# A change to a kernel

A Trainium2 kernel in raw Bass. Each change is traced through the code before it is run; then its result is given, and at the end why.

## The inputs

From the reference program:

~~~python
D_MODEL = 1024
BATCH = 1
SEQ = 512
DEPTH = 1
ATT_HEADS = 8
ATT_HD = 64
ATT_W = ATT_HEADS * ATT_HD
IDX_HEADS = 4
IDX_HD = 64
TOPK_MAX = 256
QBLOCK = 128
GLA_HEADS = 4
GLA_DK = 64
GLA_DV = 128
GLA_W = GLA_HEADS * GLA_DV
GLA_GATE_RANK = 16
GLA_TAU = 16.0
GLA_CHUNK = 64
ROPE_THETA = 500000.0
ROT_DIM = ATT_HD // 4
NORM_EPS = 1e-6
NEG = -1e30
PROJ_SIZES = (
    ATT_W, ATT_W, ATT_W,
    IDX_HEADS * IDX_HD,
    IDX_HD,
    IDX_HEADS,
    ATT_W,
    GLA_HEADS * GLA_DK,
    GLA_HEADS * GLA_DK,
    GLA_W,
    GLA_GATE_RANK,
    GLA_W,
)
PROJ_TOTAL = sum(PROJ_SIZES)
kernel_name = "hymba_dsa_gla_sandwich_block"
_drawn_inputs = setup_inputs
def setup_inputs(seed: int = 0) -> dict:
    key = jax.random.key(seed)
    ks = jax.random.split(key, 9)
    x = jax.random.normal(ks[0], (BATCH, SEQ, D_MODEL), jnp.float32)
    positions = jnp.broadcast_to(jnp.arange(SEQ, dtype=jnp.int32)[None, :], (BATCH, SEQ))
    w_in = jax.random.normal(ks[1], (D_MODEL, PROJ_TOTAL), jnp.float32) * D_MODEL ** -0.5
    w_gla_gate_up = jax.random.normal(ks[2], (GLA_GATE_RANK, GLA_HEADS * GLA_DK), jnp.float32) * GLA_GATE_RANK ** -0.5
    b_gla_gate = 0.01 * jax.random.normal(ks[3], (GLA_HEADS * GLA_DK,), jnp.float32)
    gla_norm_w = 1.0 + 0.02 * jax.random.normal(ks[4], (GLA_DV,), jnp.float32)
    w_out = jax.random.normal(ks[5], (ATT_W + GLA_W, D_MODEL), jnp.float32) * (ATT_W + GLA_W) ** -0.5
    pre_norm_w = 1.0 + 0.02 * jax.random.normal(ks[6], (D_MODEL,), jnp.float32)
    post_norm_w = 1.0 + 0.02 * jax.random.normal(ks[7], (D_MODEL,), jnp.float32)
    return {"x": x, "positions": positions, "w_in": w_in, "w_gla_gate_up": w_gla_gate_up,
            "b_gla_gate": b_gla_gate, "gla_norm_w": gla_norm_w, "w_out": w_out,
            "pre_norm_w": pre_norm_w, "post_norm_w": post_norm_w}
def setup_inputs(seed=0):
    import zlib
    import numpy as np
    out = dict(_drawn_inputs(seed))
    spreads = {}
    factors = {'b_gla_gate': 8.0, 'gla_norm_w': 4.109, 'post_norm_w': 4.057}
    for name, (base, spread) in spreads.items():
        noise = np.random.default_rng([zlib.crc32(name.encode()), seed]).standard_normal(out[name].shape)
        drawn = base * np.exp(spread * noise) if base else spread * noise
        out[name] = __import__('jax').numpy.asarray(drawn.astype(out[name].dtype))
    for name, factor in factors.items():
        out[name] = (out[name] * factor).astype(out[name].dtype)
    return out
~~~

## The kernel

This version passes the check below. Parts that the changes do not touch are left out, as marked.

~~~python
from contextlib import ExitStack
import concourse.bass as bass
from concourse import mybir
P = 128
SEQ, D_MODEL = 512, 1024
TILES = SEQ // P
KT = D_MODEL // P
ATT_HEADS, ATT_HD = 8, 64
IDX_HEADS, IDX_HD = 4, 64
GLA_HEADS, GLA_DK, GLA_DV, GATE_RANK = 4, 64, 128, 16
ATT_W, GLA_W = ATT_HEADS * ATT_HD, GLA_HEADS * GLA_DV
HALF = ATT_HD // 4 // 2
# ... lines 13 to 17 left out
LEVELS = 7
# ... lines 19 to 28 left out
CHUNKS = [
# ... lines 30 to 38 left out
C_IDX, C_GQK, C_AQ, C_AK, C_AV, C_AGATE, C_GV, C_GGATE = range(8)
NC = len(CHUNKS)
# ... lines 41 to 43 left out
IDENT, CUM, REV, CAUSAL, FREQ, NCONST = 0, 128, 256, 384, 512, 520
GENERAL = [4, 5, 6]
GENERAL_LATE = [4, 5, 6, 0, 1]
OUT_BANKS = [2, 3]
# ... lines 48 to 50 left out
def units(tiles):
    return [(t, h) for t in tiles for h in range(ATT_HEADS)]
def schedule():
    groups = [(c, half, t) for c in range(NC) for half in range(2) for t in range(TILES)]
    fill = {g: [] for g in groups}
    def at(c, half, t, *steps):
        fill[(c, half, t)].extend(steps)
    for t in range(TILES):
        at(C_IDX + 1, 0, t // 2, ("idxT", t))
        at(C_IDX + 1, 1, t // 2, ("gz", t))
        at(C_GQK + 1, 0, t, ("rowT", C_GQK, t), ("cum", t))
        at(C_AQ + 1, 0, t, ("rowT", C_AQ, t))
        at(C_AK + 1, 0, t, ("rowT", C_AK, t))
        at(C_GV + 1, 0, t, ("kv", t))
# ... lines 65 to 71 stand in the diff
        at(*groups[first + n], step)
# ... lines 73 to 127 stand in the diff
    def take(key, bank):
        jobs[key] = (bank, used[bank])
        used[bank] += 1
    late = False
    for s in plan:
        if s[0] == "proj" and s[2] == 0:
            take(("proj", s[1], s[3]), s[3])
        elif s[0] in ("xT", "idxT", "score", "gz", "rowT", "cum", "pairs", "kv", "qk", "pT", "mixT"):
            if s[0] == "kv" and s[1] == TILES - 1:
                continue
            banks = GENERAL_LATE if late else GENERAL
            take(s, banks[ring % len(banks)])
            ring += 1
        elif s[0] == "glaout":
            banks = GENERAL_LATE if late else GENERAL
            for odd in range(2):
                take((*s, odd), banks[ring % len(banks)])
                ring += 1
# ... lines 146 to 156 stand in the diff
                 consts, level_masks, out):
    plan = schedule()
    jobs = psum_jobs(plan)
    UNITS = [s[1:] for s in plan if s[0] == "qk"]
    unit_no = {u: n for n, u in enumerate(UNITS)}
    PAIRS = [s[1:] for s in plan if s[0] == "pairs"]
    x_v = x.rearrange("b (t p) d -> (b t) p d", p=P)
    out_v = out.rearrange("b (t p) d -> (b t) p d", p=P)
    w_in_v = w_in.rearrange("(p k) n -> p k n", k=KT)
    w_out_v = w_out.rearrange("(p k) n -> p k n", k=KT)
    with ExitStack() as ctx:
        place = [(nc.sbuf_base + 63) // 32 * 32]
        def put(name, shape, dt=F32, offset=None):
# ... lines 170 to 172 left out
            at = place[0] if offset is None else offset
# ... lines 174 to 176 left out
        def sb(name, shape, dt=F32, offset=None):
            return put(name, shape, dt, offset)[0]
        def sem(name):
            return ctx.enter_context(nc.semaphore(name))
        cst = sb("cst", [P, NCONST])
        lvl = sb("lvl", [P, LEVELS, P], U8)
# ... lines 183 to 191 left out
        ssq = sb("ssq", [P, 4, TILES])
# ... lines 193 to 200 left out
        oss = sb("oss", [P, 5, TILES])
        pwr = sb("pwr", [P, 1])
        xm = sb("xm", [P, TILES, D_MODEL])
        hT_hi = sb("hT_hi", [P, KT, SEQ], F32R)
        hT_lo = sb("hT_lo", [P, KT, SEQ], F32R)
        w_hi = sb("w_hi", [P, 2, KT // 2, 512], F32R)
        w_lo = sb("w_lo", [P, 2, KT // 2, 512], F32R)
        raw = sb("raw", [P, 2, KT // 2, 512])
        aqT = sb("aqT", [P, 4, SEQ])
# ... lines 210 to 216 stand in the diff
        bT = sb("bT", [P, 2, SEQ], offset=idx_at + 8192)
        qi = sb("qi", [P, 2, SEQ], offset=idx_at + 12288)
        yout = sb("yout", [P, 2, D_MODEL], offset=idx_at)
        xre = sb("xre", [P, 2, D_MODEL], offset=idx_at + 8192)
        work, work_at = put("work", [P, 1152])
# ... lines 222 to 228 stand in the diff
        og = sb("og", [P, 2, 512], offset=lg_at)
        Pb, p_at = put("Pb", [P, 2, 512])
        lgt = sb("lgt", [P, TILES, 256], offset=p_at)
        pTb, pt_at = put("pTb", [P, 2, 512])
        rel = sb("rel", [P, 2, 512], offset=pt_at)
# ... lines 234 to 253 stand in the diff
        def raw_value(n):
            pieces = [len(CHUNKS[m // 2]) if m < 2 * NC else 1 for m in range(n % 2, n + 1, 2)]
            return 16 * sum(pieces)
        def wait_full(eng, key):
            b, n = jobs[key]
            eng.wait_ge(full[b], n + 1)
            return bank[b]
        def is_free(eng, key):
            b, n = jobs[key]
            if n > 0:
                eng.wait_ge(moved[b], n)
            return bank[b]
        def wait_moved(eng, key):
            b, n = jobs[key]
            eng.wait_ge(moved[b], n + 1)
        def half_done(eng, n):
            c, half = divmod(n, 2)
            if half == 0:
                eng.wait_ge(s["t_half"], c + 1)
            else:
                wait_full(eng, ("proj", c, TILES - 1))
# ... lines 275 to 280 left out
        def filled(key):
            return full[jobs[key][0]]
        def emptied(key):
            return moved[jobs[key][0]]
# ... lines 285 to 288 left out
        def _(sp):
            def load_weights(n):
                if n >= 2:
                    if n - 2 < 2 * NC:
                        sp.wait_ge(s["a_whi"], n - 1)
                        sp.wait_ge(s["v_wlo"], n - 1)
                    else:
                        sp.wait_ge(s["a_wo"], 2 * (n - 1 - 2 * NC))
                        sp.wait_ge(s["v_wo"], 2 * (n - 1 - 2 * NC))
                if n < 2 * NC:
                    c, half = divmod(n, 2)
                    col = 0
                    for first, width in CHUNKS[c]:
                        sp.dma_start(raw[:, n % 2, :, col:col + width],
                                     w_in_v[:, half * KT // 2:(half + 1) * KT // 2, first:first + width]
                                     ).then_inc(d_raw[n % 2], 16)
                        col += width
                else:
                    j = n - 2 * NC
                    sp.dma_start(raw[:, n % 2, :, :].rearrange("p k n -> p (k n)"),
# ... lines 309 to 320 stand in the diff
            sp.wait_ge(s["v_bias"], TILES - 1)
            sp.dma_start(postw[:, :], post_norm_w.partition_broadcast(P)).then_inc(d_post, 16)
            wait_moved(sp, ("glaout", TILES - 1, 1))
            for t in range(2):
                sp.dma_start(xre[:, t % 2, :], x_v[t]).then_inc(d_xre[t % 2], 16)
            for t in range(TILES):
                for n in range(2):
                    cols = slice(512 * n, 512 * (n + 1))
                    sp.wait_ge(s["v_y"], 2 * t + n + 1)
                    sp.dma_start(out_v[t][:, cols], yout[:, t % 2, cols]).then_inc(d_out[t % 2], 16)
                if t + 2 < TILES:
                    sp.dma_start(xre[:, t % 2, :], x_v[t + 2]).then_inc(d_xre[t % 2], 16)
            for n in range(2):
                sp.wait_ge(d_out[n], 16 * TILES)
        @block.tensor
        def _(pe):
            def xT(t, g):
# ... lines 338 to 344 stand in the diff
                    last = nc.tensor.transpose(b[:, P * j:P * (j + 1)], xm[:, t, k::KT], ident())
                last.then_inc(filled(("xT", t, g)), 1)
            def proj(c, half, t):
                n, w = 2 * c + half, WIDTH[c]
                b = bank[t]
                if t == 0:
# ... lines 351 to 357 stand in the diff
                    k = half * (KT // 2) + j
                    h_hi, h_lo = (a[:, k, P * t:P * (t + 1)] for a in (hT_hi, hT_lo))
                    v_hi, v_lo = (a[:, n % 2, j, 0:w] for a in (w_hi, w_lo))
                    nc.tensor.matmul(b[:, 0:w], h_hi, v_hi, start=(k == 0), stop=False)
                    nc.tensor.matmul(b[:, 0:w], h_hi, v_lo, start=False, stop=False)
                    last = nc.tensor.matmul(b[:, 0:w], h_lo, v_hi, start=False, stop=(k == KT - 1))
                if half == 1:
                    last.then_inc(full[t], 1)
                if half == 0 and t == TILES - 1:
                    last.then_inc(s["t_half"], 1)
            def idxT_(t):
                pe.wait_ge(s["g_rope"], t + 1)
                b = is_free(pe, ("idxT", t))
                for j in range(4):
                    last = nc.tensor.transpose(b[:, P * j:P * (j + 1)], idxrow[:, t, P * j:P * (j + 1)], ident())
                last.then_inc(filled(("idxT", t)), 1)
            def score(t, h):
# ... lines 375 to 378 left out
                lo = 64 * (h % 2)
                nc.tensor.matmul(b[:, 0:n], idxT[lo:lo + 64, h // 2, P * t:P * (t + 1)], idxT[lo:lo + 64, 2, 0:n],
                                 start=True, stop=True).then_inc(filled(("score", t, h)), 1)
            def gz(t):
                wait_moved(pe, ("idxT", t))
                if t == 0:
                    pe.wait_ge(d_small, 48)
                b = is_free(pe, ("gz", t))
                nc.tensor.matmul(b[:, 0:256], idxT[0:GATE_RANK, 3, P * t:P * (t + 1)], wup[:, :],
                                 start=True, stop=True).then_inc(filled(("gz", t)), 1)
            def rowT(c, t):
                src = row if c != C_GQK else grow
                if c == C_GQK:
                    wait_moved(pe, ("proj", c, t))
                else:
                    pe.wait_ge(s["g_rope"], TILES * (1 + (C_AQ, C_AK).index(c)) + t + 1)
                b = is_free(pe, ("rowT", c, t))
                for j in range(4):
                    last = nc.tensor.transpose(b[:, P * j:P * (j + 1)], src[:, t, P * j:P * (j + 1)], ident())
# ... lines 398 to 403 stand in the diff
                                     start=True, stop=True)
                nc.tensor.matmul(b[:, 256:512], cst[:, REV:REV + P], lg[:, t, :],
                                 start=True, stop=True).then_inc(filled(("cum", t)), 1)
            def pairs(lev, odd):
                key = ("pairs", lev, odd)
                pe.wait_ge(s["v_X"], 2 * (lev + 1))
                b = is_free(pe, key)
                for n in range(GLA_HEADS // 2 * TILES):
                    g, t = divmod(n, TILES)
                    x = X[64 * odd:64 * odd + 64, lev % 2, g, P * t:P * (t + 1)]
                    for part in range(1 if lev == 0 else 2):
                        a, c = (0, 64) if lev == 0 else (64 * part, 64 * part)
                        last = nc.tensor.matmul(b[64 * part:64 * part + 64, 64 * n:64 * (n + 1)],
                                                x[:, a:a + 64], x[:, c:c + 64], start=True, stop=True)
                last.then_inc(filled(key), 1)
            def kv(t):
# ... lines 420 to 422 left out
                wait_moved(pe, ("proj", C_GV, t))
                b = is_free(pe, ("kv", t))
                for h in range(GLA_HEADS):
                    lo = 64 * (h % 2)
                    last = nc.tensor.matmul(b[lo:lo + 64, P * (h // 2):P * (h // 2 + 1)],
# ... lines 428 to 430 left out
            def glaout(t):
# ... lines 432 to 437 left out
                for odd in range(2):
                    key = ("glaout", t, odd)
                    b = is_free(pe, key)
                    for h in range(odd, GLA_HEADS, 2):
                        lo, o = 64 * odd, b[:, P * (h // 2):P * (h // 2 + 1)]
                        last = nc.tensor.matmul(o, AT[:, h, t, :], gv[:, t, P * h:P * (h + 1)],
                                                start=True, stop=(t == 0))
                        if t > 0:
                            last = nc.tensor.matmul(o, qi[lo:lo + 64, h // 2, P * t:P * (t + 1)],
                                                    S[lo:lo + 64, t - 1, h // 2, :], start=False, stop=True)
                    last.then_inc(filled(key), 1)
            def qk_(t, h):
                n, lo = (t + 1) * P, 64 * (h % 2)
# ... lines 451 to 453 left out
                nc.tensor.matmul(b[:, 0:n], aqT[lo:lo + 64, h // 2, P * t:P * (t + 1)], akT[lo:lo + 64, h // 2, 0:n],
                                 start=True, stop=True).then_inc(filled(("qk", t, h)), 1)
            def pT(t, h):
# ... lines 457 to 459 left out
                for j in range(t + 1):
                    last = nc.tensor.transpose(b[:, P * j:P * (j + 1)], Pb[:, u % 2, P * j:P * (j + 1)], ident())
                last.then_inc(filled(("pT", t, h)), 1)
            def pv(t, h):
                u = unit_no[(t, h)]
                wait_moved(pe, ("pT", t, h))
                if h == 0:
                    wait_moved(pe, ("proj", C_AV, t))
                    is_free(pe, ("att", t))
                b = bank[O_BANK]
                for j in range(t + 1):
                    last = nc.tensor.matmul(b[:, 64 * h:64 * (h + 1)], pTb[:, u % 2, P * j:P * (j + 1)],
                                            av[:, j, 64 * h:64 * (h + 1)], start=(j == 0), stop=(j == t))
                if h == ATT_HEADS - 1:
                    last.then_inc(full[O_BANK], 1)
                else:
                    last.then_inc(s["t_pv"], 1)
            def mixT(t, g):
                pe.wait_ge(s["v_am"], t + 1)
                pe.wait_ge(s["v_gm"], GLA_HEADS * (t + 1))
                b = is_free(pe, ("mixT", t, g))
# ... lines 481 to 504 stand in the diff
            for step in plan:
                if step[0] in parts:
                    parts[step[0]](*step[1:])
        @block.scalar
        def _(act):
            act.dma_start(prew[:, :], pre_norm_w.rearrange("(p k) -> p k", k=KT)).then_inc(d_prew, 16)
            act.dma_start(pos[:, :], positions).then_inc(d_pos, 16)
            act.dma_start(wup[:, :], w_up).then_inc(d_small, 16)
            act.dma_start(bgate[:, :], b_gate.partition_broadcast(P)).then_inc(d_small, 16)
            act.dma_start(glaw[:, :], gla_norm_w.partition_broadcast(P)).then_inc(d_small, 16)
            def angles():
                act.wait_ge(s["v_ang"], 9)
# ... lines 517 to 521 left out
            def prep(n):
# ... lines 523 to 526 left out
                nc.scalar.activation(w_hi[:, n % 2, :, 0:w], raw[:, n % 2, :, 0:w], ACT.Copy).then_inc(s["a_whi"], 1)
            def xT(t, g):
                j = 2 * t + g
                wait_moved(act, ("xT", t, g))
                nc.scalar.activation(hT_hi[:, 4 * g:4 * g + 4, P * t:P * (t + 1)],
                                     row[:, j % 4, :].rearrange("p (k n) -> p k n", k=4),
                                     ACT.Copy).then_inc(s["a_hTh"], 1)
            def ssq_(t):
# ... lines 535 to 537 left out
                nc.scalar.activation(E[:, :, :].rearrange("p a b -> p (a b)"), xm[:, t, :], ACT.Square,
                                     accum_out=ssq[:, 0, t:t + 1]).then_inc(s["a_ssq"], 1)
            def evac(c, t):
# ... lines 541 to 581 left out
            def cum(t):
# ... lines 583 to 586 left out
                nc.scalar.activation(lg[:, t, :], b[:, 256:512], ACT.Exp, scale=1 / 16).then_inc(emptied(key), 1)
            def rowT(c, t):
                key = ("rowT", c, t)
                b = wait_full(act, key)[:, :].rearrange("p (k n) -> p k n", k=4)
                if c == C_GQK:
                    nc.scalar.activation(gqkT[:, 0:2, P * t:P * (t + 1)], b[:, 0:2, :], ACT.Copy, scale=GLA_DK ** -0.5)
                    nc.scalar.activation(gqkT[:, 2:4, P * t:P * (t + 1)], b[:, 2:4, :], ACT.Copy)\
                        .then_inc(emptied(key), 1)
                else:
                    dst = aqT if c == C_AQ else akT
                    nc.scalar.activation(dst[:, :, P * t:P * (t + 1)], b, ACT.Copy).then_inc(emptied(key), 1)
            def exp_level(lev):
                half = P // 2 >> lev
                e = E[:, :, :].rearrange("p g (n i) -> p (g n) i", i=2 * half)
                act.wait_ge(s["v_D"], lev + 1)
                nc.scalar.activation(e[:, :, 0:half], e[:, :, 0:half], ACT.Exp, scale=-1 / 16).then_inc(s["a_E"], 1)
# ... lines 603 to 608 stand in the diff
                exp_level(0)
            def level(lev):
                if lev + 1 < LEVELS:
                    exp_level(lev + 1)
            def pairs(lev, odd):
                if lev > 0:
                    return
                key = ("pairs", lev, odd)
                b = wait_full(act, key)
                act.wait_ge(s["g_init"], 4)
                nc.scalar.activation(AT[0:64, odd::2, :, 64:128],
                                     b[0:64, :].rearrange("p (g t n) -> p g t n", g=GLA_HEADS // 2, t=TILES),
                                     ACT.Copy).then_inc(emptied(key), 1)
            def qk_(t, h):
                u, n = unit_no[(t, h)], (t + 1) * P
                wait_moved(act, ("qk", t, h))
                nc.scalar.activation(Pb[:, u % 2, 0:n], Pb[:, u % 2, 0:n], ACT.Exp, bias=nmax[:, u:u + 1], scale=-1.0,
                                     accum_out=psums[:, u:u + 1]).then_inc(s["a_p"], 1)
            def pT(t, h):
# ... lines 628 to 633 left out
                nc.scalar.activation(pTb[:, u % 2, 0:n], b[:, 0:n], ACT.Copy).then_inc(emptied(key), 1)
            def glaout(t):
                wait_moved(act, ("glaout", t, 0))
                wait_moved(act, ("glaout", t, 1))
                for h in range(GLA_HEADS):
                    if GLA_HEADS * t + h > 0:
                        act.wait_ge(s["a_gsq"], GLA_HEADS * t + h)
                    nc.scalar.activation(E[:, 0, 0:P], og[:, t % 2, P * h:P * (h + 1)], ACT.Square,
                                         accum_out=gss[:, 0, GLA_HEADS * t + h:GLA_HEADS * t + h + 1])\
                        .then_inc(s["a_gsq"], 1)
# ... lines 644 to 650 stand in the diff
                nc.scalar.activation(w_hi[:, k // 4, k % 4:k % 4 + 2, :], src[:, :, 512:1024], ACT.Copy)\
# ... lines 652 to 668 stand in the diff
            for step in plan:
                if step[0] in parts:
                    parts[step[0]](*step[1:])
        @block.vector
        def _(dve):
            V = nc.vector
            def angles():
                a, turns, r, c = (ang[:, n, :, :] for n in range(4))
                magic = 1.5 * 2.0 ** 23
                steps = [
# ... lines 679 to 686 left out
                    lambda: V.tensor_scalar(r, r, PI_BELOW, -PI_BELOW, ALU.min, ALU.max),
                    lambda: V.scalar_tensor_tensor(c, r, -1.0, r, ALU.mult, ALU.min),
                    lambda: V.tensor_scalar(c, c, PI / 2, None, ALU.add),
                ]
                dve.wait_ge(d_pos, 16)
                dve.wait_ge(d_cst, 16)
                for n, step in enumerate(steps):
# ... lines 694 to 718 stand in the diff
                V.tensor_tensor(w_lo[:, n % 2, :, 0:w], raw[:, n % 2, :, 0:w], w_hi[:, n % 2, :, 0:w].bitcast(F32),
                                ALU.subtract).then_inc(s["v_wlo"], 1)
            def evac(c, t):
                if c not in (C_AGATE, C_GGATE):
                    return
                o = 0 if c == C_AGATE else ATT_W
                wait_moved(dve, ("proj", c, t))
                g = xm[:, t, o:o + 512]
                V.scalar_tensor_tensor(g, th[:, :], 1.0, g, ALU.add, ALU.mult).then_inc(s["v_gate"], 1)
            def cand(t):
                at = sum((u + 1) * P for u in range(1, t))
                return work[:, at:at + (t + 1) * P]
            def bias_of(t):
                if t == 0:
                    return cst[:, CAUSAL:CAUSAL + P]
                at = sum((u + 1) * P for u in range(1, t))
                return bias[:, at:at + (t + 1) * P]
            def score(t, h):
# ... lines 737 to 739 left out
                if h == 0:
                    V.tensor_scalar(dst, rel[:, i % 2, 0:n], wt, None, ALU.mult).then_inc(s["v_score"], 1)
                    return
                dve.wait_ge(s["v_score"], 5 * (t - 1) + h)
                V.scalar_tensor_tensor(dst, rel[:, i % 2, 0:n], wt, dst, ALU.mult, ALU.add).then_inc(s["v_score"], 1)
# ... lines 745 to 747 left out
                    V.tensor_tensor(dst, dst, cst[:, CAUSAL:CAUSAL + P], ALU.add).then_inc(s["v_score"], 1)
# ... lines 749 to 759 left out
                    V.tensor_scalar(bias_of(t), cand(t), TAKEN, NEG, ALU.is_gt, ALU.mult).then_inc(s["v_bias"], 1)
# ... lines 761 to 770 left out
            def qkdiag():
# ... lines 772 to 774 left out
                V.tensor_tensor(prod, grow[:, :, 0:256], grow[:, :, 256:512], ALU.mult).then_inc(s["v_qk"], 1)
# ... lines 776 to 779 left out
                V.tensor_scalar(qkd[:, 1, :], qkd[:, 0, :], GLA_DK ** -0.5, None, ALU.mult).then_inc(s["v_qk"], 1)
# ... lines 781 to 792 left out
            def qinter():
                wait_moved(dve, ("rowT", C_GQK, TILES - 1))
                dve.wait_ge(s["a_dec"], 2)
                V.tensor_tensor(qi[:, :, :], gqkT[:, 0:2, :], E[:, :, :], ALU.mult).then_inc(s["v_qi"], 1)
                diff(0)
            def level(lev):
# ... lines 799 to 805 left out
                V.tensor_tensor(x[:, :, 0:half], k[:, :, 0:half], e[:, :, 0:half], ALU.mult).then_inc(s["v_X"], 1)
                V.tensor_tensor(x[:, :, half:], q[:, :, half:], e[:, :, half:], ALU.mult).then_inc(s["v_X"], 1)
                if lev + 1 < LEVELS:
                    diff(lev + 1)
            def pairs(lev, odd):
# ... lines 811 to 816 left out
                for part in range(2):
                    at = slice(64 * part, 64 * part + 64)
                    last = V.copy_predicated(
# ... lines 820 to 823 left out
            def kv(t):
# ... lines 825 to 834 left out
                for g in range(2):
                    last = V.scalar_tensor_tensor(S[:, t, g, :], S[:, t - 1, g, :], dec[:, g, t:t + 1],
                                                  b[:, P * g:P * (g + 1)], ALU.mult, ALU.add)
                last.then_inc(emptied(key), 1)
            def glaout(t):
# ... lines 840 to 842 left out
                for odd in range(2):
                    key = ("glaout", t, odd)
                    b = wait_full(dve, key)
                    for h in range(odd, GLA_HEADS, 2):
                        n = GLA_HEADS * t + h
                        last = V.scalar_tensor_tensor(og[:, t % 2, P * h:P * (h + 1)], gv[:, t, P * h:P * (h + 1)],
# ... lines 849 to 851 left out
            def glafin(t):
# ... lines 853 to 868 left out
            def pT(t, h):
# ... lines 870 to 875 left out
                V.tensor_copy(pTb[:, u % 2, 0:n], b[:, 0:n]).then_inc(emptied(key), 1)
            def attfin(t):
                key = ("att", t)
                dve.wait_ge(s["a_p"], ATT_HEADS * (t + 1))
# ... lines 880 to 882 left out
                dve.wait_ge(s["v_gate"], t + 1)
                V.tensor_tensor(xm[:, t, 0:ATT_W], b[:, :], xm[:, t, 0:ATT_W], ALU.mult).then_inc(emptied(key), 1)
# ... lines 885 to 887 left out
                V.tensor_tensor(heads, heads, rinv[:, ATT_HEADS * t:ATT_HEADS * (t + 1)].unsqueeze(2)
                                .broadcast_to([P, ATT_HEADS, ATT_HD]), ALU.mult).then_inc(s["v_am"], 1)
            def wprep(j):
# ... lines 891 to 893 left out
                V.tensor_tensor(hT_lo[:, k:k + 2, :], src[:, :, 0:512], hT_hi[:, k:k + 2, :].bitcast(F32),
                                ALU.subtract).then_inc(s["v_wo"], 1)
                dve.wait_ge(s["a_wo"], 2 * j + 2)
                V.tensor_tensor(w_lo[:, k // 4, k % 4:k % 4 + 2, :], src[:, :, 512:1024],
                                w_hi[:, k // 4, k % 4:k % 4 + 2, :].bitcast(F32), ALU.subtract)\
                    .then_inc(s["v_wo"], 1)
            def mixT(t, g):
# ... lines 901 to 909 stand in the diff
                dve.wait_ge(s["g_ors"], 2 * t + 1)
# ... lines 911 to 949 stand in the diff
                pool.wait_ge(s["g_rstd"], 1)
                G.tensor_tensor(ssq[:, 2, :], ssq[:, 1, :], pwr[:, :].broadcast_to([P, TILES]), ALU.pow)\
                    .then_inc(s["g_rstd"], 1)
                pool.wait_ge(s["g_rstd"], 2)
                G.tensor_scalar(ssq[:, 3, :], ssq[:, 2, :], 0.5, None, ALU.mult).then_inc(s["g_rstd"], 1)
            def rope(a, t):
                heads = a.shape[1]
# ... lines 957 to 964 left out
                G.tensor_tensor(by_cos, x4, cosd[:, t, :, :].rearrange("p a b -> p (a b)").unsqueeze(1)
                                .broadcast_to([P, heads, 2 * HALF]), ALU.mult).then_inc(s["g_ropet"], 1)
# ... lines 967 to 972 left out
            def evac(c, t):
                if c == C_IDX:
# ... lines 975 to 979 left out
                    G.tensor_copy(idxrow[:, t, 320:384], idxrow[:, t, 256:320]).then_inc(s["g_rope"], 1)
                elif c in (C_AQ, C_AK):
                    wait_moved(pool, ("proj", c, t))
                    rope(row[:, t, :].rearrange("p (h n) -> p h n", h=ATT_HEADS), t).then_inc(s["g_rope"], 1)
                elif c == C_GGATE:
                    pool.wait_ge(s["v_gate"], TILES + t + 1)
                    if t == 0:
                        pool.wait_ge(d_small, 48)
# ... lines 988 to 990 left out
            def level(lev):
                if lev > 0:
                    return
                pool.wait_ge(s["v_qk"], 3)
                for t in range(TILES - 1):
                    wait_moved(pool, ("rowT", C_GQK, t))
                    wait_moved(pool, ("cum", t))
                    k = grow[:, t, 256:512]
                    G.tensor_tensor(k, k, lg[:, t, :], ALU.mult).then_inc(s["g_kt"], 1)
            def glaout(t):
                n = GLA_HEADS * t
                pool.wait_ge(s["a_gsq"], n + GLA_HEADS)
                G.tensor_scalar(gss[:, 1, n:n + 4], gss[:, 0, n:n + 4], 1 / GLA_DV, EPS, ALU.mult, ALU.add)\
                    .then_inc(s["g_grs"], 1)
# ... lines 1005 to 1018 stand in the diff
def kernel(**inputs):
    import numpy as np
    import concourse.bacc as bacc
    from concourse.bass_utils import run_bass_kernel_spmd as run
    nc = bacc.Bacc("TRN2", target_bir_lowering=False, num_devices=1)
    i = np.arange(P)
    consts = np.zeros((P, NCONST), np.float32)
# ... lines 1026 to 1032 left out
    masks = np.stack([(far >> (LEVELS - 1 - lev) == 1) & (i[None, :] > i[:, None]) for lev in range(LEVELS)], 1)
# ... lines 1034 to 1040 left out
    for name, a in arrays.items():
        aps.append(nc.dram_tensor(name, a.shape, mybir.dt.from_np(a.dtype), kind="ExternalInput").ap())
# ... lines 1043 to 1045 left out
~~~

## The check

Each version is built for the chip and then run in the instruction-level simulator with its race detector on. The run must end, and the outputs must be finite and agree with the reference within bounds. A version can fail by a data race, a semaphore race, a deadlock, NaN or inf, wrong values, a read of memory that it has not written, or a refusal by the build. The simulator fills memory that was never written with NaN and refuses most reads of bytes that still belong to an earlier tile. The race detector takes semaphore waits and drains, with what follows from them, as order. Queue order serves between TensorE's matmuls and transposes, except in the row-tile case below; on another engine it does not order a compute instruction's write after an earlier compute instruction's read, whatever the distance. It also counts as data races, when nothing orders them, two engines on one PSUM bank and 32-partition quadrant, reads included; two matmuls from different row tiles of one tiling mode into one bank and quadrant; and two Pool instructions in which different Q7 cores both read or both write the same 16 partitions, the cores being counted from each operand's start partition. A wait on an engine's compute instruction covers its earlier compute instructions. Most reads of SBUF or PSUM bytes last written under another tensor's name are refused, padding included.

## Change 1, to the kernel above

~~~diff
--- before.py
+++ after.py
@@ -65,7 +65,8 @@
     for t in range(1, TILES):
         at(*groups[groups.index((C_IDX + 1, 0, 1)) + t], *[("score", t, h) for h in range(IDX_HEADS)])
     at(C_IDX + 1, 1, 2, ("logalpha",))
-    at(C_GQK + 1, 1, 0, ("qkdiag",), ("qinter",))
+    at(C_GQK + 1, 0, 0, ("qkdiag",))
+    at(C_GQK + 1, 0, 3, ("qinter",), ("level", 0))
     first = groups.index((C_IDX + 1, 1, 1))
     rounds = [("topk", t, r) for t in range(1, TILES) for r in range(ROUNDS)]
     for n, step in enumerate(rounds):
@@ -73,55 +74,52 @@
     first, last = groups.index((C_GQK + 1, 1, 1)), groups.index((C_GV, 0, 3))
     for n in range(2 * LEVELS):
         lev, odd = divmod(n, 2)
-        g = groups[first + n * (last - first) // (2 * LEVELS - 1)]
-        if odd == 0:
-            at(*g, ("level", lev))
-        at(*g, ("pairs", lev, odd))
+        g = first + n * (last - first) // (2 * LEVELS - 1)
+        if odd == 0 and lev > 0:
+            at(*groups[g - 2], ("level", lev))
+        at(*groups[g], ("pairs", lev, odd))
     first = groups.index((C_AV + 1, 0, 0))
     for n, u in enumerate(units(range(TILES - 1))):
         at(*groups[first + n], ("unit", *u))
     for t in range(2):
         at(NC - 1, 1, t + 1, ("glaout", t))
         at(NC - 1, 1, t + 2, ("glafin", t))
-    plan = [("xT", 0, 0), ("xT", 0, 1), ("prep", 0), ("xT", 1, 0), ("xT", 1, 1)]
+    at(NC - 1, 1, 0, ("wprep", 0))
+    at(NC - 1, 1, 2, ("wprep", 1))
+    plan = [("xT", 0, 0), ("xT", 0, 1), ("prep", 0), ("xT", 1, 0), ("ssq", 0), ("xT", 1, 1)]
     for c, half, t in groups:
         plan.append(("proj", c, half, t))
         n = 2 * c + half
         if n == 0:
-            plan += [[("prep", 1), ("xT", 2, 0), ("xT", 2, 1)], [("xT", 3, 0), ("xT", 3, 1)],
-                     [("angles",)], [("ssq", u) for u in range(TILES)]][t]
+            plan += [[("xT", 2, 0), ("prep", 1), ("ssq", 1), ("xT", 2, 1)], [("xT", 3, 0), ("ssq", 2), ("xT", 3, 1)],
+                     [("angles",), ("ssq", 3)], [("masks",)]][t]
         elif t == 0 and n < 2 * NC - 1:
             plan.append(("prep", n + 1))
         if half == 1:
             plan.append(("evac", c, t))
         plan += fill[(c, half, t)]
-    post = units([TILES - 1])
-    between = [[("wprep", 0)], [("wprep", 1)], [("glaout", 2), ("wprep", 2)], [("wprep", 3), ("glafin", 2)],
-               [("mixT", 0, 0), ("mixT", 0, 1), ("glaout", 3)], [("glafin", 3)], [("mixT", 1, 0), ("mixT", 1, 1)], []]
-    for u, steps in zip(post, between):
+    between = [[("glaout", 2), ("wprep", 2)], [("wprep", 3), ("glafin", 2)], [("glaout", 3), ("mixT", 0, 0), ("mixT", 0, 1)],
+               [("glafin", 3), ("mixT", 1, 0), ("mixT", 1, 1)], [("mixT", 2, 0), ("mixT", 2, 1)], [("outp", 0, 0)],
+               [("outp", 0, 1), ("fin", 0)], [("outp", 1, 0)]]
+    for u, steps in zip(units([TILES - 1]), between):
         plan.append(("unit", *u))
         plan += steps
-    plan += [("outp", 0), ("mixT", 2, 0), ("mixT", 2, 1), ("fin", 0), ("outp", 1), ("mixT", 3, 0), ("mixT", 3, 1),
-             ("fin", 1), ("outp", 2), ("fin", 2), ("outp", 3), ("fin", 3)]
-    out, made = [], []
-    def behind(k):
-        if 0 <= k - 1 < len(made):
-            out.append(("pT", *made[k - 1]))
-        if 0 <= k - 2 < len(made):
-            out.append(("pv", *made[k - 2]))
-            if made[k - 2][1] == ATT_HEADS - 1:
-                out.append(("attfin", made[k - 2][0]))
-    left = 2
+    plan += [("behind",), ("outp", 1, 1), ("fin", 1), ("behind",), ("outp", 2, 0), ("mixT", 3, 0), ("mixT", 3, 1),
+             ("outp", 2, 1), ("fin", 2), ("outp", 3, 0), ("outp", 3, 1), ("fin", 3)]
+    out, all_units, n = [], units(range(TILES)), 0
     for step in plan:
+        if step[0] not in ("unit", "behind"):
+            out.append(step)
+            continue
         if step[0] == "unit":
-            made.append(step[1:])
             out.append(("qk", *step[1:]))
-            behind(len(made) - 1)
-        else:
-            out.append(step)
-            if len(made) == TILES * ATT_HEADS and left:
-                behind(len(made) + 2 - left)
-                left -= 1
+        if 0 < n <= len(all_units):
+            out.append(("pT", *all_units[n - 1]))
+        if n > 1:
+            out.append(("pv", *all_units[n - 2]))
+            if all_units[n - 2][1] == ATT_HEADS - 1:
+                out.append(("attfin", all_units[n - 2][0]))
+        n += 1
     return out
 def psum_jobs(plan):
     jobs, used, ring = {}, [0] * 8, 0
@@ -146,11 +144,8 @@
         elif s[0] == "pv" and s[2] == 0:
             take(("att", s[1]), O_BANK)
         elif s[0] == "outp":
-            for n, b in enumerate(OUT_BANKS):
-                take(("outp", s[1], n), b)
-        if s[0] == "wprep":
-            if not late:
-                ring = 0
+            take(s, OUT_BANKS[s[2]])
+        if s == ("proj", NC - 1, 1, TILES - 1):
             late = True
     return jobs
 def layer_kernel(nc, x, positions, w_in, w_up, b_gate, gla_norm_w, w_out, pre_norm_w, post_norm_w,
@@ -210,7 +205,6 @@
         akT = sb("akT", [P, 4, SEQ])
         av = sb("av", [P, TILES, ATT_W])
         row, row_at = put("row", [P, TILES, 512])
-        mT_hi = sb("mT_hi", [P, 2, KT, P], F32R, offset=row_at)
         idxrow, idx_at = put("idxrow", [P, TILES, 512])
         idxT = sb("idxT", [P, 4, SEQ])
         gqkT = sb("gqkT", [P, 4, SEQ], offset=idx_at)
@@ -222,7 +216,6 @@
         postw = sb("postw", [P, D_MODEL], offset=work_at)
         bias = sb("bias", [P, 1280])
         grow, grow_at = put("grow", [P, TILES, 512])
-        mT_lo = sb("mT_lo", [P, 2, KT, P], F32R, offset=grow_at)
         gv, gv_at = put("gv", [P, TILES, GLA_W])
         X = sb("X", [P, 2, 2, SEQ], offset=gv_at)
         lg, lg_at = put("lg", [P, TILES, 256])
@@ -234,20 +227,24 @@
         E = sb("E", [P, 2, SEQ])
         AT, at_at = put("AT", [P, GLA_HEADS, TILES, P])
         lvl_in = sb("lvl_in", [P, LEVELS, P], I32, offset=at_at)
+        mT_hi, mT_lo = ([sb(f"mT_{part}{t}", [P, KT, P], F32R, offset=at + 4 * P * KT * n)
+                         for t, (at, n) in enumerate(places)] for part, places in (
+            ("hi", [(row_at, 0), (row_at, 1), (at_at, 0), (gv_at, 0)]),
+            ("lo", [(grow_at, 0), (grow_at, 1), (at_at, 1), (gv_at, 1)])))
         S = sb("S", [P, TILES - 1, 2, GLA_DV])
         th = sb("th", [P, 512])
         assert place[0] <= nc.sbuf_usable_end, place[0] - nc.sbuf_usable_end
         bank = [ctx.enter_context(nc.psum_tensor(f"bank{n}", [P, 512], F32)) for n in range(8)]
         full = [sem(f"bank{n}_full") for n in range(8)]
         moved = [sem(f"bank{n}_moved") for n in range(8)]
-        d_cst, d_prew, d_small, d_mask, d_pos, d_post = (sem(n) for n in (
-            "d_cst", "d_prew", "d_small", "d_mask", "d_pos", "d_post"))
+        d_ident, d_cst, d_prew, d_small, d_mask, d_pos, d_post = (sem(n) for n in (
+            "d_ident", "d_cst", "d_prew", "d_small", "d_mask", "d_pos", "d_post"))
         d_x = [sem(f"d_x{t}") for t in range(TILES)]
         d_raw = [sem(f"d_raw{n}") for n in range(2)]
         d_xre = [sem(f"d_xre{n}") for n in range(2)]
         d_out = [sem(f"d_out{n}") for n in range(2)]
         names = ("a_ssq a_hTh a_whi a_ang a_th a_la a_dec a_E a_p a_gsq a_mTh a_osq a_wo "
-                 "v_hTl v_wlo v_ang v_score v_cand v_best v_bias v_lg v_gate v_qk v_qi v_D v_X "
+                 "g_hTl v_wlo v_ang v_score v_cand v_best v_bias v_lg v_gate v_qk v_qi v_D v_X "
                  "v_gm v_rinv v_am v_mean v_y v_wo "
                  "g_init g_rstd g_ropet g_rope g_iw g_kt g_gate g_grs g_ors t_half t_pv").split()
         s = {n: sem(n) for n in names}
@@ -309,12 +306,12 @@
                                  w_out_v[:, 2 * j:2 * j + 2, :].rearrange("p k n -> p (k n)")
                                  ).then_inc(d_raw[n % 2], 16)
             sp.dma_start(xm[:, 0, :], x_v[0]).then_inc(d_x[0], 16)
-            sp.dma_start(cst[:, :], consts).then_inc(d_cst, 16)
+            sp.dma_start(cst[:, 0:P], consts[:, 0:P]).then_inc(d_ident, 16)
             load_weights(0)
-            sp.dma_start(xm[:, 1, :], x_v[1]).then_inc(d_x[1], 16)
+            for t in range(1, TILES):
+                sp.dma_start(xm[:, t, :], x_v[t]).then_inc(d_x[t], 16)
             load_weights(1)
-            for t in range(2, TILES):
-                sp.dma_start(xm[:, t, :], x_v[t]).then_inc(d_x[t], 16)
+            sp.dma_start(cst[:, P:], consts[:, P:]).then_inc(d_cst, 16)
             sp.dma_start(lvl_in[:, :, :], level_masks).then_inc(d_mask, 16)
             for n in range(2, 2 * NC + WOUT_PIECES):
                 load_weights(n)
@@ -338,7 +335,7 @@
                 if g == 0:
                     pe.wait_ge(d_x[t], 16)
                     if t == 0:
-                        pe.wait_ge(d_cst, 16)
+                        pe.wait_ge(d_ident, 16)
                 b = is_free(pe, ("xT", t, g))
                 for j in range(4):
                     k = 4 * g + j
@@ -351,7 +348,7 @@
                     pe.wait_ge(s["a_whi"], n + 1)
                     pe.wait_ge(s["v_wlo"], n + 1)
                 if n == 0:
-                    pe.wait_ge(s["v_hTl"], 2 * (t + 1))
+                    pe.wait_ge(s["g_hTl"], 2 * (t + 1))
                 if half == 0:
                     is_free(pe, ("proj", c, t))
                 for j in range(KT // 2):
@@ -398,6 +395,7 @@
                 last.then_inc(filled(("rowT", c, t)), 1)
             def cum(t):
                 pe.wait_ge(s["v_lg"], 1)
+                pe.wait_ge(d_cst, 16)
                 b = is_free(pe, ("cum", t))
                 for g in range(2):
                     nc.tensor.matmul(b[:, P * g:P * (g + 1)], lg[:, t, P * g:P * (g + 1)], cst[:, CUM:CUM + P],
@@ -481,24 +479,27 @@
                 for j in range(4):
                     last = nc.tensor.transpose(b[:, P * j:P * (j + 1)], xm[:, t, 4 * g + j::KT], ident())
                 last.then_inc(filled(("mixT", t, g)), 1)
-            def outp(t):
-                if t == 0:
+            def outp(t, n):
+                key = ("outp", t, n)
+                if t == 0 and n == 0:
                     pe.wait_ge(s["a_wo"], 2 * WOUT_PIECES)
                     pe.wait_ge(s["v_wo"], 2 * WOUT_PIECES)
-                wait_moved(pe, ("mixT", t, 0))
-                wait_moved(pe, ("mixT", t, 1))
-                for n in range(2):
-                    b = is_free(pe, ("outp", t, n))
-                    for k in range(KT):
-                        m_hi, m_lo = (a[:, t % 2, k, :] for a in (mT_hi, mT_lo))
-                        if n == 0:
-                            v_hi, v_lo = hT_hi[:, k, :], hT_lo[:, k, :]
-                        else:
-                            v_hi, v_lo = (a[:, k // 4, k % 4, :] for a in (w_hi, w_lo))
-                        nc.tensor.matmul(b[:, :], m_hi, v_hi, start=(k == 0), stop=False)
-                        nc.tensor.matmul(b[:, :], m_hi, v_lo, start=False, stop=False)
-                        last = nc.tensor.matmul(b[:, :], m_lo, v_hi, start=False, stop=(k == KT - 1))
-                    last.then_inc(full[OUT_BANKS[n]], 1)
+                if n == 0:
+                    wait_moved(pe, ("mixT", t, 0))
+                    wait_moved(pe, ("mixT", t, 1))
+                b = is_free(pe, key)
+                if t > 0:
+                    pe.wait_ge(s["a_osq"], 2 * (t - 1) + n + 1)
+                for k in range(KT):
+                    m_hi, m_lo = mT_hi[t][:, k, :], mT_lo[t][:, k, :]
+                    if n == 0:
+                        v_hi, v_lo = hT_hi[:, k, :], hT_lo[:, k, :]
+                    else:
+                        v_hi, v_lo = (a[:, k // 4, k % 4, :] for a in (w_hi, w_lo))
+                    nc.tensor.matmul(b[:, :], m_hi, v_hi, start=(k == 0), stop=False)
+                    nc.tensor.matmul(b[:, :], m_hi, v_lo, start=False, stop=False)
+                    last = nc.tensor.matmul(b[:, :], m_lo, v_hi, start=False, stop=(k == KT - 1))
+                last.then_inc(filled(key), 1)
             parts = {"xT": xT, "proj": proj, "idxT": idxT_, "score": score, "gz": gz, "rowT": rowT, "cum": cum,
                      "pairs": pairs, "kv": kv, "glaout": glaout, "qk": qk_, "pT": pT, "pv": pv, "mixT": mixT,
                      "outp": outp}
@@ -603,6 +604,7 @@
                 nc.scalar.activation(e[:, :, half:], e[:, :, half:], ACT.Exp, scale=1 / 16).then_inc(s["a_E"], 1)
             def qinter():
                 act.wait_ge(s["v_qk"], 3)
+                wait_moved(act, ("cum", TILES - 1))
                 nc.scalar.activation(E[:, :, :], bT[:, :, :], ACT.Exp, scale=1 / 16).then_inc(s["a_dec"], 1)
                 act.wait_ge(s["a_dec"], 1)
                 nc.scalar.activation(dec[:, :, :], E[:, :, P - 1::P], ACT.Copy).then_inc(s["a_dec"], 1)
@@ -644,7 +646,9 @@
             def wprep(j):
                 act.wait_ge(d_raw[j % 2], raw_value(2 * NC + j))
                 if j == 0:
-                    wait_full(act, ("proj", NC - 1, TILES - 1))
+                    half_done(act, 2 * NC - 2)
+                if 2 * j == KT // 2:
+                    half_done(act, 2 * NC - 1)
                 src = raw[:, j % 2, :, :].rearrange("p (k m) n -> p k (m n)", k=2)
                 k = 2 * j
                 nc.scalar.activation(hT_hi[:, k:k + 2, :], src[:, :, 0:512], ACT.Copy).then_inc(s["a_wo"], 1)
@@ -652,17 +656,14 @@
                     .then_inc(s["a_wo"], 1)
             def mixT(t, g):
                 b = wait_full(act, ("mixT", t, g))
-                if t >= 2:
-                    wait_full(act, ("outp", t - 2, 1))
-                nc.scalar.activation(mT_hi[:, t % 2, 4 * g:4 * g + 4, :], b[:, :].rearrange("p (k n) -> p k n", k=4),
+                nc.scalar.activation(mT_hi[t][:, 4 * g:4 * g + 4, :], b[:, :].rearrange("p (k n) -> p k n", k=4),
                                      ACT.Copy).then_inc(s["a_mTh"], 1)
-            def outp(t):
-                for n in range(2):
-                    b = wait_full(act, ("outp", t, n))
-                    if 2 * t + n > 0:
-                        act.wait_ge(s["a_osq"], 2 * t + n)
-                    nc.scalar.activation(E[:, n, :], b[:, :], ACT.Square, accum_out=oss[:, n, t:t + 1])\
-                        .then_inc(s["a_osq"], 1)
+            def outp(t, n):
+                b = wait_full(act, ("outp", t, n))
+                if 2 * t + n > 0:
+                    act.wait_ge(s["a_osq"], 2 * t + n)
+                nc.scalar.activation(E[:, n, :], b[:, :], ACT.Square, accum_out=oss[:, n, t:t + 1])\
+                    .then_inc(s["a_osq"], 1)
             parts = {"prep": prep, "xT": xT, "ssq": ssq_, "angles": angles, "evac": evac, "idxT": idxT_, "score": score,
                      "logalpha": logalpha, "cum": cum, "rowT": rowT, "qinter": qinter, "level": level, "pairs": pairs, "qk": qk_,
                      "pT": pT, "glaout": glaout, "wprep": wprep, "mixT": mixT, "outp": outp}
@@ -694,25 +695,17 @@
                     if n > 0:
                         dve.wait_ge(s["v_ang"], n)
                     step().then_inc(s["v_ang"], 1)
-            def low_h(j):
-                t, g = divmod(j, 2)
-                dve.wait_ge(s["a_hTh"], j + 1)
-                at = (slice(None), slice(4 * g, 4 * g + 4), slice(P * t, P * (t + 1)))
-                V.tensor_tensor(hT_lo[at], row[:, j % 4, :].rearrange("p (k n) -> p k n", k=4),
-                                hT_hi[at].bitcast(F32), ALU.subtract).then_inc(s["v_hTl"], 1)
             def xT(t, g):
                 key, j = ("xT", t, g), 2 * t + g
                 b = wait_full(dve, key)
                 if j == 0:
                     dve.wait_ge(d_prew, 16)
+                if j >= 4:
+                    dve.wait_ge(s["g_hTl"], j - 3)
                 V.tensor_tensor(row[:, j % 4, :].rearrange("p (k n) -> p k n", k=4),
                                 b[:, :].rearrange("p (k n) -> p k n", k=4),
                                 prew[:, 4 * g:4 * g + 4].unsqueeze(2).broadcast_to([P, 4, P]),
                                 ALU.mult).then_inc(emptied(key), 1)
-                if j > 0:
-                    low_h(j - 1)
-                if j == 2 * TILES - 1:
-                    low_h(j)
             def prep(n):
                 w = WIDTH[n // 2]
                 dve.wait_ge(s["a_whi"], n + 1)
@@ -901,9 +894,18 @@
                 key = ("mixT", t, g)
                 dve.wait_ge(s["a_mTh"], 2 * t + g + 1)
                 b = bank[jobs[key][0]]
-                V.tensor_tensor(mT_lo[:, t % 2, 4 * g:4 * g + 4, :], b[:, :].rearrange("p (k n) -> p k n", k=4),
-                                mT_hi[:, t % 2, 4 * g:4 * g + 4, :].bitcast(F32), ALU.subtract)\
+                V.tensor_tensor(mT_lo[t][:, 4 * g:4 * g + 4, :], b[:, :].rearrange("p (k n) -> p k n", k=4),
+                                mT_hi[t][:, 4 * g:4 * g + 4, :].bitcast(F32), ALU.subtract)\
                     .then_inc(emptied(key), 1)
+            def outp(t, n):
+                key = ("outp", t, n)
+                b = wait_full(dve, key)
+                if t == 0 and n == 0:
+                    dve.wait_ge(d_post, 16)
+                if t >= 2 and n == 0:
+                    dve.wait_ge(d_out[t % 2], 32 * (t // 2))
+                cols = slice(512 * n, 512 * (n + 1))
+                V.tensor_tensor(yout[:, t % 2, cols], b[:, :], postw[:, cols], ALU.mult).then_inc(emptied(key), 1)
             def fin(t):
                 c = slice(t, t + 1)
                 dve.wait_ge(s["a_osq"], 2 * (t + 1))
@@ -911,39 +913,40 @@
                 V.scalar_tensor_tensor(oss[:, 3, c], oss[:, 1, c], 1 / D_MODEL, oss[:, 2, c], ALU.mult, ALU.add)\
                     .then_inc(s["v_mean"], 1)
                 dve.wait_ge(s["g_ors"], 2 * t + 2)
-                if t == 0:
-                    dve.wait_ge(d_post, 16)
-                if t >= 2:
-                    dve.wait_ge(d_out[t % 2], 32 * (t // 2))
                 dve.wait_ge(d_xre[t % 2], 16 * (t // 2 + 1))
                 for n in range(2):
-                    cols = slice(512 * n, 512 * (n + 1))
-                    y = yout[:, t % 2, cols]
-                    V.scalar_tensor_tensor(y, bank[OUT_BANKS[n]][:, :], oss[:, 4, c], postw[:, cols],
-                                           ALU.mult, ALU.mult).then_inc(emptied(("outp", t, n)), 1)
                     wait_moved(dve, ("outp", t, n))
-                    V.tensor_tensor(y, y, xre[:, t % 2, cols], ALU.add).then_inc(s["v_y"], 1)
+                    y = yout[:, t % 2, 512 * n:512 * (n + 1)]
+                    V.scalar_tensor_tensor(y, y, oss[:, 4, c], xre[:, t % 2, 512 * n:512 * (n + 1)],
+                                           ALU.mult, ALU.add).then_inc(s["v_y"], 1)
             parts = {"prep": prep, "xT": xT, "angles": angles, "evac": evac, "score": score, "topk": topk, "gz": gz,
                      "logalpha": logalpha, "qkdiag": qkdiag, "qinter": qinter, "level": level, "pairs": pairs,
                      "kv": kv, "glaout": glaout, "glafin": glafin, "qk": qk_, "pT": pT, "attfin": attfin,
-                     "wprep": wprep, "mixT": mixT, "fin": fin}
+                     "wprep": wprep, "mixT": mixT, "outp": outp, "fin": fin}
             for step in plan:
                 if step[0] in parts:
                     parts[step[0]](*step[1:])
         @block.gpsimd
         def _(pool):
             G = nc.gpsimd
+            G.memset(pwr[:, :], -0.5).then_inc(s["g_init"], 1)
             G.memset(idxrow[:, :, IW0 + IDX_HEADS:], 0.0).then_inc(s["g_init"], 1)
-            G.memset(pwr[:, :], -0.5).then_inc(s["g_init"], 1)
-            pool.wait_ge(d_mask, 16)
-            G.tensor_copy(lvl[:, :, :], lvl_in[:, :, :]).then_inc(s["g_init"], 1)
-            pool.wait_ge(s["g_init"], 3)
-            G.memset(AT[:, :, :, :], 0.0).then_inc(s["g_init"], 1)
-            pool.wait_ge(s["g_init"], 4)
             roped = [0]
+            def masks():
+                pool.wait_ge(d_mask, 16)
+                G.tensor_copy(lvl[:, :, :], lvl_in[:, :, :]).then_inc(s["g_init"], 1)
+                pool.wait_ge(s["g_init"], 3)
+                G.memset(AT[:, :, :, :], 0.0).then_inc(s["g_init"], 1)
+            def xT(t, g):
+                j = 2 * t + g
+                pool.wait_ge(s["a_hTh"], j + 1)
+                at = (slice(None), slice(4 * g, 4 * g + 4), slice(P * t, P * (t + 1)))
+                G.tensor_tensor(hT_lo[at], row[:, j % 4, :].rearrange("p (k n) -> p k n", k=4),
+                                hT_hi[at].bitcast(F32), ALU.subtract).then_inc(s["g_hTl"], 1)
             def ssq_(t):
                 if t < TILES - 1:
                     return
+                pool.wait_ge(s["g_init"], 2)
                 pool.wait_ge(s["a_ssq"], TILES)
                 G.tensor_scalar(ssq[:, 1, :], ssq[:, 0, :], 1 / D_MODEL, EPS, ALU.mult, ALU.add)\
                     .then_inc(s["g_rstd"], 1)
@@ -1005,14 +1008,19 @@
                 pool.wait_ge(s["g_grs"], 2 * t + 1)
                 G.tensor_tensor(gss[:, 2, n:n + 4], gss[:, 1, n:n + 4], pwr[:, :].broadcast_to([P, 4]), ALU.pow)\
                     .then_inc(s["g_grs"], 1)
-            def outp(t):
+            def outp(t, n):
+                if n > 0:
+                    return
                 pool.wait_ge(s["a_osq"], 2 * t + 1)
                 c = slice(t, t + 1)
                 G.tensor_scalar(oss[:, 2, c], oss[:, 0, c], 1 / D_MODEL, EPS, ALU.mult, ALU.add)\
                     .then_inc(s["g_ors"], 1)
+            def fin(t):
+                c = slice(t, t + 1)
                 pool.wait_ge(s["v_mean"], t + 1)
                 G.tensor_tensor(oss[:, 4, c], oss[:, 3, c], pwr[:, :], ALU.pow).then_inc(s["g_ors"], 1)
-            parts = {"ssq": ssq_, "evac": evac, "level": level, "glaout": glaout, "outp": outp}
+            parts = {"masks": masks, "xT": xT, "ssq": ssq_, "evac": evac, "level": level, "glaout": glaout,
+                     "outp": outp, "fin": fin}
             for step in plan:
                 if step[0] in parts:
                     parts[step[0]](*step[1:])
~~~

### Trace

1. The hunks in order:
   - Schedule: `qkdiag`, `qinter` and `level 0` move earlier, and later levels move two groups ahead of their pairs. `wprep` 0 and 1 move into chunk 7. `outp` is split per half. The tail loop is rewritten.
   - `psum_jobs`: `take(s, OUT_BANKS[s[2]])` on banks 2 and 3. `late` now starts at `("proj", 7, 1, 3)`.
   - SBUF: `mT_hi` and `mT_lo` become four tiles each, over row, grow, AT and gv.
   - Semaphores: `d_ident` is new, and `g_hTl` replaces `v_hTl`.
   - SP: the DMA order changes and `cst` is loaded in two parts.
   - PE: waits on `d_ident`, `g_hTl` and `d_cst`; `outp(t, n)` waits on `a_osq`.
   - ACT: `qinter` waits for `cum`; `wprep`, `mixT` and `outp` change.
   - DVE: `low_h` goes, a new `outp` writes `yout`, and `fin` works in SBUF.
   - Pool: `masks` is deferred; `xT` computes `hT_lo`; `fin` is split off.

2. Level order. `first` is the index of (2,1,1), 16+4+1 = 21, and `last` is (6,0,3), 51.
   - n=1: `pairs(0,1)` goes at 21+2 = 23. n=2: g = 25, so `level 1` goes at 23, appended after it.
   - n=6: g = 34, `level 3` at 32. `pairs(2,1)`, n=5, is also at 32 and was appended first.
   - n=12: g = 48, `level 6` at 46. `pairs(5,1)` is at 21+25 = 46, again first.
   
   Is any level ahead of the pairs of the previous one? No. `level 0` is at (2,0,3), index 19, after `qinter`. The last pair stays at 51, before `gv` evacuation at 52, so the X/gv overlay keeps its boundary.

3. `qinter` at (2,0,3). `qi` overlays the second half of `idxT`. The scores are at indices 10 to 12 and `gz` at 12 and 13. DVE runs `wait_moved(dve, ("rowT", C_GQK, TILES - 1))`, which follows a PE full increment later than those reads. ACT adds `wait_moved(act, ("cum", TILES - 1))` before reading `bT`. Pool `level(0)` rewrites the keys only after `v_qk` 3 and the moved counts of `rowT` and `cum`. This closes.

4. Pool `xT`: j runs 0 to 7. It waits `a_hTh >= j+1`, then reads `row[:, j%4]`. ACT had itself waited for the DVE write of that slot. DVE at j=4 waits `g_hTl >= 1`, so Pool has read slot 0, and ACT had too since Pool waited for it. At j=7 it waits 4. PE at t=3 waits `g_hTl >= 8`. All operands are SBUF and start at partition 0, so each Q7 core keeps its own 16 partitions. Closed.

5. Pool startup. `pwr` and the `idxrow` memset raise `g_init` to 2, then the lvl copy to 3 and the AT memset to 4. `ssq_` waits 2 before using `pwr`, and it precedes `masks` in the plan. SP issues the mask DMA with no blocking wait ahead of it, so `masks` cannot hang. ACT still waits `g_init` 4 before writing AT. The DVE `pairs` waits are in left-out lines. The identity columns are 0 to 127, matching `d_ident`; `angles` and `cum` wait `d_cst` for the rest.

6. `wprep`. j=0 and 1 write hT k 0 to 3 and w slot 0, both last read by half 14. `half_done(act, 14)` waits `t_half >= 8`, already issued at (7,0,3). j=2 writes k 4 and 5 and slot 1, after `half_done(act, 15)`. `load_weights(16)` waits `a_whi` and `v_wlo` 15; `load_weights(18)` waits `a_wo` and `v_wo` 2. Counts close.

7. mT places. Each tile is 8*128*4 = 4096 bytes, and AT and gv are 8192 each, so two fit in each. `mixT(2)` comes after `glaout(3)` in the plan, and ACT writes after PE's full, so PE's AT reads are over. `mixT(3)` follows `v_gm >= 16`, so DVE's gv reads are over. Halves `g=0` and `g=1` fill k 0 to 7 before `outp` reads them. Closed.

8. Tail loop. There are 32 units. The first `behind` has n=32: `pT` of unit 31 and `pv` of unit 30. The second has n=33: `pv` of unit 31 and `attfin 3`, before `mixT(3)`. For Pool, `g_ors` alternates `outp(t,0)` and `fin(t)`: 1, 2, 3 up to 8, matching DVE's `2*t+1` and `2*t+2`. `outp(2,0)` on DVE waits `d_out[0] >= 32`, the two stores of tile 0, issued after `fin(0)`. No cycle appears.

9. PSUM banks 2 and 3 in `outp`. ACT:
   `b = wait_full(act, ("outp", t, n))`, then `nc.scalar.activation(E[:, n, :], b[:, :], ACT.Square, ...)`.
   DVE:
   `b = wait_full(dve, key)`, then `V.tensor_tensor(yout[:, t % 2, cols], b[:, :], postw[:, cols], ALU.mult)`.
   
   Does anything put one read before the other? Take t=0, n=0, bank 2, all 128 partitions and 512 columns. Both engines wait for the same `full[2]` count. ACT's only other wait, on `a_osq`, is skipped because 2t+n = 0. DVE adds only `d_post`, raised by an SP DMA after `v_bias`; it says nothing of the Square.
   
   The old `fin` read the banks after `dve.wait_ge(s["a_osq"], 2 * (t + 1))`. That wait remains in `fin`, but the PSUM read has moved to `outp`, ahead of it. `wait_full` contains only `eng.wait_ge(full[b], n + 1)`. In the reverse direction, ACT does not wait for moved on this key.

10. Later trips. At t=1, n=0, ACT waits `a_osq >= 2`, its own counts. DVE again waits only `full[2]`. At t=2, DVE's `d_out` wait reaches back through `fin(0)` to the Squares of tile 0, never to tile 2's. At t=3, n=1, bank 3, neither has an edge to the other. PE's `pe.wait_ge(s["a_osq"], 2 * (t - 1) + n + 1)` protects the Activation reader from the next overwrite, but puts no order between the two readers. All eight pairs are open.

11. Is read beside read harmless? The Trainium skill's PSUM page says it is not: ScalarE-read with VectorE-read on one bank and quadrant raises `PSUM_COLLISION`, and colliding readers mostly get wrong data. The check counts it as a data race, reads included. `mixT` by contrast is sound: DVE waits `a_mTh >= 2t+g+1`, ACT's read of that bank.

12. Other `outp` overlays. `yout` covers `gqkT`, whose last DVE reads are tied to `v_X`, then PE pairs, then DVE's wait on those pairs. `xre` starts loading after `glaout(3,1)` moved, when `qi` is no longer read. The load of `xre` t+2 waits `v_y` 2t+2, after `fin(t)`. These close.

13. Weighing. The printed counts show no deadlock, and the overlays that can be followed are ordered. The unordered ACT and DVE reads of bank 2 at `outp(0,0)` exist on every schedule, since both are released by the same PE increment. Left-out lines in other steps are unlikely to add an edge between these two fully printed functions. The forecast is a data race report as a PSUM bank conflict, first at `outp(0,0)`.

Verdict before the run: it fails with a data race (chance of passing: 3 in 100).

### Result

The version failed with a data race.

~~~text
PsumBankConflict: PSUM bank conflict (core 0): DVE READ(bank2) and the earlier Activation READ(bank2) both use PSUM bank 2, partitions 0-31, and nothing orders them: the earlier instruction is Activation instruction #222 and engine DVE is only synchronized with Activation instructions through #219.
Prior Instruction I-2661 : ACT Activation wait:S[bank2_full]>=9 out=[dt.float32@E_100_set:[[1024, 128], [1, 512]], dt.float32@oss_69_set:[[20, 128], [1, 1]]] in=[dt.float32@bank2_set:[[512, 128], [1, 512]], 0, 1, 0] func=ActivationFunctionType.Square  update:S[a_osq]++1
Current Instruction I-3381 : DVE TensorTensor wait:S[d_post]>=16 out=[dt.float32@yout_86_set:[[2048, 128], [1, 512]]] in=[dt.float32@bank2_set:[[512, 128], [1, 512]], dt.float32@postw_89_set:[[1024, 128], [1, 512]]] op=AluOpType.mult  update:S[bank2_moved]++1
~~~

## Trying a fix

Step 9 of the trace found this fault. In the message, Activation instruction #222 is the Square, raising `a_osq`; the DVE TensorTensor writing `yout` reads bank 2 but is synchronized with Activation only through #219. DVE needs the matching `a_osq` count in all eight `outp` pairs.

~~~diff
--- before.py
+++ after.py
@@ -903,4 +903,5 @@
                 if t == 0 and n == 0:
                     dve.wait_ge(d_post, 16)
+                dve.wait_ge(s["a_osq"], 2 * t + n + 1)
                 if t >= 2 and n == 0:
                     dve.wait_ge(d_out[t % 2], 32 * (t // 2))
~~~

Square number 2t+n+1 raises `a_osq` to exactly the awaited count, so each DVE read follows the Activation read of its bank, and the `moved` count then covers both readers. The Square waits only for `full` and earlier Squares, so no cycle through DVE's `outp` appears. The remaining risk is a second fault behind the first, in the relocated overlays or in left-out waits; the traced orders make that the smaller share. Chance of passing: 85 in 100.

The patched version passed the check.

The run confirms the patch under the check's schedule; the patched version was not run on a chip. It cures the fault: each DVE read of a bank now follows its Square. The wait also holds DVE's later instructions until that Square, and the Activation instructions before it, are done. No part of the change is lost. The wait on `a_osq` in PE `outp` becomes redundant, since the moved count that `is_free` awaits now follows the Square.

## Why change 1 failed

The rule is in the check's text, which counts reads on one PSUM bank and quadrant, and in the Trainium skill's PSUM page. Before the change the DVE read sat in `fin`, behind `dve.wait_ge(s["a_osq"], 2 * (t + 1))`. A chip is exposed to harm whenever the two reads overlap; this kernel on a chip: not run.

The trace in hindsight. Step 9 decided it, naming the very pair that the check reported; step 11 supplied the rule that two reads also conflict. The result settles step 9 for this pair; the other seven of the eight pairs in step 10 follow from the code, and no run reported them. Step 12 on the last DVE reads of `gqkT` and step 5 on the DVE `pairs` waits rested on left-out lines. The trace named no second fault, and the patched version showed none.

To carry over. When a PSUM read moves from one function to an earlier one, list the waits it leaves behind, and check for an order against every other engine that reads the same bank and quadrant, since two reads that nothing orders can collide too, and waiting for the same full count does not order them.
